# A change to a kernel

A Trainium2 kernel in raw Bass. Each change is traced through the code before it is run; then its result is given, and at the end why.

## The inputs

From the reference program:

~~~python
D_MODEL = 1024
BATCH = 1
SEQ = 512
DEPTH = 1
MIX_WIDTH = D_MODEL
ATTN_WIDTH = MIX_WIDTH // 2
POOL_WIDTH = MIX_WIDTH - ATTN_WIDTH
N_DIFF_HEADS = 4
DIFF_HEAD_DIM = ATTN_WIDTH // (2 * N_DIFF_HEADS)
DIFF_VALUE_DIM = 2 * DIFF_HEAD_DIM
ROT_DIM = DIFF_HEAD_DIM // 4
ROPE_THETA = 500000.0
Q_BLOCK = 128
POOL_WINDOWS = (2, 4, 8, 16)
N_POOL_GROUPS = len(POOL_WINDOWS)
POOL_GROUP_DIM = POOL_WIDTH // N_POOL_GROUPS
IN_COLS = 3 * ATTN_WIDTH + POOL_WIDTH
N_EXPERT_GROUPS = 4
EXPERTS_PER_GROUP = 8
N_EXPERTS = N_EXPERT_GROUPS * EXPERTS_PER_GROUP
TOP_K_IN_GROUP = 2
D_EXPERT = D_MODEL // 2
MOE_BLOCK = 128
RMS_EPS = 1e-6
N_MOD = 6
DEPTH_2 = 2
F32 = jnp.float32
GDN_HEADS = 6
GDN_DK = 64
GDN_DV = 64
GDN_CONV = 5
GDN_CHUNK = 64
GDN_QK_W = GDN_HEADS * GDN_DK
GDN_W = GDN_HEADS * GDN_DV
GDN_QKV_W = 2 * GDN_QK_W + GDN_W
MLA_HEADS = 6
MLA_NOPE = 64
MLA_ROPE = 32
MLA_V = 64
MLA_Q_RANK = 192
MLA_KV_RANK = 128
MLA_QBLOCK = 128
ROPE_THETA_2 = 10000.0
RWKV_HEADS = 4
def setup_inputs(seed=0):
    out = dict(first_inputs(seed))
    for name, value in second_inputs(seed + 1).items():
        if name != "x":
            out[name + "_2"] = value
    return out
def setup_inputs(seed=0):
    import zlib
    import numpy as np
    out = dict(_drawn_inputs(seed))
    spreads = {}
    factors = {'norm1_g': 8.0,
     'lambda_q1': 64.0,
     'lambda_k1': 7.563,
     'lambda_q2': 5.569,
     'lambda_k2': 8.0,
     'subln_g': 8.0,
     'pool_scale': 3.464,
     'norm2_g': 7.787,
     'b_router_group': 8.0,
     'b_router_expert': 8.0,
     'gdn_norm_g_2': 6.115,
     'mla_q_norm_g_2': 8.0,
     'mla_kv_norm_g_2': 8.0,
     'rwkv_w2_2': 3.186,
     'rwkv_a0_2': 3.741,
     'rwkv_k_k_2': 6.19,
     'rwkv_k_a_2': 5.74,
     'rwkv_ln_g_2': 6.559,
     'rwkv_ln_b_2': 7.101,
     'final_norm_g_2': 8.146}
    for name, (base, spread) in spreads.items():
        noise = np.random.default_rng([zlib.crc32(name.encode()), seed]).standard_normal(out[name].shape)
        drawn = base * np.exp(spread * noise) if base else spread * noise
        out[name] = jnp.asarray(drawn.astype(out[name].dtype))
    for name, factor in factors.items():
        out[name] = (out[name] * factor).astype(out[name].dtype)
    return out
~~~

## The kernel

This version passes the check below. Parts that the changes do not touch are left out, as marked.

~~~python
from contextlib import ExitStack
import numpy as np
import concourse.bass as bass
from concourse import mybir
F32 = mybir.dt.float32
I32 = mybir.dt.int32
U32 = mybir.dt.uint32
ALU = mybir.AluOpType
ACT = mybir.ActivationFunctionType
AX = mybir.AxisListType
P = 128
T = 512
D = 1024
KD = D // P
TT = T // P
UNIT = 4096
SLOTS = 6
EPS = 1e-6
HEADS, HD = 4, 64
N_EXP, FE = 32, 512
# ... lines 21 to 24 left out
N_BLK = N_EXP + N_MORE
# ... lines 26 to 40 left out
N_CN = _cols(CN, [("ident", 128), ("ones", 128), ("blk", 128), ("rotA", 128), ("cosA", 512), ("sinA", 512),
# ... lines 42 to 60 left out
def take(eng, sem, value=1):
    eng.wait_ge(sem, value)
    eng.sem_clear(sem)
class Count:
    def __init__(self, eng, sem):
        self.eng, self.sem, self.n = eng, sem, 0
# ... lines 67 to 74 left out
        self.eng, self.sem, self.n = eng, sem, 0
# ... lines 76 to 89 left out
def build(nc, xT_d, par1, row1, cn, invcnt, w_ada, w_in, w_pool, w_out, w_rg, w_re, w_gate, w_up, w_down,
          w2, out):
    ctx = ExitStack()
    with ctx:
# ... lines 94 to 96 left out
        def sem(name):
            if name not in sems:
                sems[name] = ctx.enter_context(nc.semaphore(name))
            return sems[name]
# ... lines 101 to 110 left out
        first_only = ("silu_c", "raw_ready", "v_ready", "u_ready", "qk_ready", "mix_ready", "x_mixed", "router_loaded",
                      "pool_w_loaded", "scores_done", "pooled", "params_loaded", "choices_full", "h_stored", "h_ready",
                      "x_loaded", "y_stored", "routed", "y_summed")
# ... lines 114 to 121 left out
        xT = sb("xT", [P, KD, T])
        hT = sb("hT", [P, KD, T])
        ARENA = 39300
        arena = sb("arena", [P, ARENA])
        ring = arena[:, 0:SLOTS * UNIT].rearrange("p (s n) -> p s n", s=SLOTS)
# ... lines 127 to 131 left out
        work = arena[:, SLOTS * UNIT:SLOTS * UNIT + 13000]
        banks = ctx.enter_context(nc.psum_tensor("bank", [P, 8, 512], F32))
        bank = [banks[:, i, :] for i in range(8)]
        for_act = [sem(f"for_act{i}") for i in range(8)]
        for_dve = [sem(f"for_dve{i}") for i in range(8)]
        bank_free = [sem(f"bank_free{i}") for i in range(8)]
        slot_full = [sem(f"slot_full{i}") for i in range(SLOTS)]
        slot_free = [sem(f"slot_free{i}") for i in range(SLOTS)]
# ... lines 140 to 145 left out
        ident, ones, blk = const("ident"), const("ones"), const("blk")
# ... lines 147 to 163 left out
        ar = Area()
        qkT = ar(8, T)
        v_tok = ar(TT, 512)
        u_pad = ar(4, T + 2 * POOL_PAD)
        att0 = ar.at
        raw = ar(2, T)
        rtmp = ar(2, T)
        ar.at = att0
# ... lines 172 to 177 stand in the diff
        sq = sb("sq", [P, 2, T])
        rs = sb("rs", [P, T])
        gs = sb("gs", [P, 2, 8])
        mixT = hT
        lgT = sq[0:36, 0, :]
        pool_w = sb("pool_w", [P, 4, P])
        w_router = sb("w_router", [P, KD, 36])
        stat = small[:, 32:48].rearrange("p (a b) -> p a b", a=2)
# ... lines 186 to 210 left out
        M12, Ms = am(2, TT, N_EXP), am(TT, N_EXP)
        M1, M2 = M12[:, 0], M12[:, 1]
        posn, prod, prod12 = am(TT, N_EXP), am(TT, N_EXP), am(2, TT, N_EXP)
        nblk, ends, base = am(N_EXP), am(N_EXP), am(N_EXP)
        before = am(TT, N_EXP)
        dst_f, more_f = am(2, TT), am(MORE)
        more_t = am(N_MORE, N_EXP)
# ... lines 218 to 231 left out
        out_at = len(units) - 2
        N1 = len(units)
        assert N1 % SLOTS == 0
        def slot(n, k=8):
            return ring[:, n % SLOTS, :].rearrange("p (k n) -> p k n", k=k)
# ... lines 237 to 282 left out
        R_k = [sq[:, d, :].rearrange("p (s t n) -> p s t n", s=2, t=TT) for d in range(2)]
# ... lines 284 to 318 left out
            return r_wa[:, 0, :] if i == 6 else (r_r, r_k, r_v)[i // 2][:, i % 2, :]
        rx = Area(0, arena, 2 * UNIT)
        r_bt, r_kmt = rx(2, 2, T), rx(2, 2, T)
        r_ktok = [rx(TT, P) for _ in range(2)]
        r_BT, r_Bn = [rx(T) for _ in range(2)], [rx(T) for _ in range(2)]
        r_X = [mix[:, 3 + d, :] for d in range(2)]
        la = Area(W0, arena, ARENA)
        m_cq, m_ckv, m_kr, m_tmp = la(2, T), la(1, T), la(1, T), la(2, T)
# ... lines 327 to 332 stand in the diff
        m_gate = la(8, T)
        GATED = (0, 1, 2, 6, 7, 3, 4, 5)
        def sp_second(sp):
            take(sp, sem("go_sp"))
            with sp.Fori(0, LAYERS) as l:
                def unit(n):
                    take(sp, slot_free[n % 2])
# ... lines 340 to 352 stand in the diff
                unit(6)
                take(sp, sem("go_sp"))
                uq = w2["mla_w_uq"][bass.ds(l, 1)]
                sp.dma_start(m_wuq[:, 0, :], uq[:, 0:P, :].rearrange("a k n -> k (a n)")).then_inc(sem("small_w_full"), 16)
                sp.dma_start(m_wuq[0:64, 1, :], uq[:, P:192, :].rearrange("a k n -> k (a n)")).then_inc(sem("small_w_full"), 16)
                sp.dma_start(m_wukv, w2["mla_w_ukv"][bass.ds(l, 1)].rearrange("a k n -> k (a n)")).then_inc(sem("small_w_full"), 16)
                for n in range(7, 10):
                    unit(n)
                take(sp, sem("go_sp"))
            out_tiles = out.rearrange("(k p) t -> p k t", p=P)
            for k in range(KD):
                sp.wait_ge(sem("tiles_full"), k + 1)
# ... lines 365 to 371 stand in the diff
                    if tiles:
                        pe.wait_ge(sem("tiles_full"), k + 1)
                    m = pe.matmul(bank[b][lo:lo + w, :], slot2(n)[:, k, c:c + w], hT[:, k, :], start=(k == 0), stop=(k == KD - 1))
                if tiles:
                    pe.sem_clear(sem("tiles_full"))
                return m
            def ts(t):
# ... lines 379 to 384 left out
            def norm_over_heads(i=0):
                j = i % 2
                take(pe, bank_free[6 + j])
                take(pe, sem(f"sq_full{j}"))
                pe.matmul(bank[6 + j][:, :], blk, sq[:, j, :], start=True, stop=True).then_inc(for_act[6 + j], 1)
# ... lines 390 to 690 left out
            def sumsq_tile(i):
                if i == 0:
                    take(pe, bank_free[1])
                take(pe, sem(f"sq_full{i % 2}"))
                last = i == KD - 1
                pe.matmul(bank[1][:, :], ones, sq[:, i % 2, :], start=(i == 0), stop=last)\
                  .then_inc(for_act[1] if last else sem(f"sq_free{i % 2}"), 1)
            with pe.Fori(0, LAYERS) as l:
                for i in range(9):
# ... lines 700 to 711 left out
                    if 1 <= i < 7:
                        j = i - 1
                        take(pe, bank_free[RS_BANK[j]])
                        take(pe, sem(f"sq_full{j % 2}"))
                        pe.matmul(bank[RS_BANK[j]][:, :], blk, sq[:, j % 2, :], start=True, stop=True).then_inc(sem(f"sq_free{j % 2}"), 1)
                    if i == 6:
# ... lines 718 to 723 left out
                        for f in range(2):
                            m = pe.matmul(bank[2 + 3 * f][:, 64:112], ones[half(f), :], g_g[half(f)].rearrange("p t c -> p (t c)"),
# ... lines 726 to 772 left out
                sumsq(4, 2, 0, rows=[P, 64])
                sumsq(6, 1, 0)
# ... lines 775 to 800 left out
                raw_full.clear()
                for t in range(TT):
                    take(pe, bank_free[6 + t % 2])
                    pe.matmul(bank[6 + t % 2][:, 0:384], m_ckv[:, 0, ts(t)],
                              m_wukv.rearrange("p (h x) -> p h x", h=MH)[:, :, 64:128], start=True, stop=True)\
                      .then_inc(for_act[6 + t % 2], 1)
                gate(6, 6)
                gate(7, 7)
# ... lines 809 to 826 stand in the diff
                            take(pe, bank_free[6 + hp % 2])
                        for kt in range(TT):
                            for e in range(2):
                                m = pe.matmul(bank[6 + hp % 2][64 * e:64 * e + 64, ts(q)],
                                              m_vtok[:, kt, (2 * hp + e) * 64:(2 * hp + e + 1) * 64], m_wT[:, p % 2, e, ts(kt)],
                                              start=(kt == 0), stop=(kt == TT - 1))
                        m.then_inc(for_dve[6 + hp % 2] if q == TT - 1 else sem("turned_used"), 1)
                pe.sem_clear(sem("probs_ready"))
                pe.sem_clear(sem("turned_ready"))
                for m_ in range(8):
                    n, b = 8 + m_ // 4, 4 + m_ % 4
                    if m_ % 4 == 0:
                        take(pe, slot_full[n % 2], 16)
                    take(pe, bank_free[b])
                    for i, k in enumerate(GATED):
                        if m_ == 0:
                            pe.wait_ge(sem("tiles_full"), i + 1)
                        m = pe.matmul(bank[b][:, :], slot2(n)[:, k, (m_ % 4) * P:(m_ % 4 + 1) * P], mix[:, k, :],
                                      start=(i == 0), stop=(i == KD - 1))
# ... lines 846 to 854 stand in the diff
                chain(act.activation(dst, src, func, **kw))
                act.sem_inc(bank_free[b], 1)
            def meet():
                act.sem_inc(sem("act_here"), 1)
                take(act, sem("go_act"))
            def square(src, j, rows=P):
                take(act, sem(f"sq_free{j}"))
                act.activation(sq[0:rows, j, :], src, ACT.Square).then_inc(sem(f"sq_full{j}"), 1)
            def root(b, scale, last=0, eps=eps_col, bias=None):
# ... lines 864 to 867 left out
                act.sem_inc(sem(f"sq_free{last}"), 1)
                kw = {} if bias is None else {"bias": bias}
                act.activation(rs[:], rs[:], ACT.Exp, scale=-0.5, **kw).then_inc(sem("rs_full"), 1)
            def roots(n, src, buf, scale, bias=lambda i: None):
                def logarithm(i):
                    move(6 + i % 2, buf(i), bank[6 + i % 2][:, :], ACT.Ln, bias=eps_col, scale=scale)
                    act.sem_inc(sem(f"sq_free{i % 2}"), 1)
# ... lines 875 to 886 left out
            def squares():
                for i in range(KD):
                    act.wait_ge(sem("x_tiles"), i + 1)
                    square(xT[:, i, :], i % 2)
# ... lines 891 to 908 left out
            with act.Fori(0, LAYERS) as l:
                for i in range(9):
# ... lines 911 to 915 left out
                    if i % 3 == 2:
                        act.sem_inc(slot_free[(i // 3) % 2], 1)
# ... lines 918 to 921 left out
                    if i == 5:
# ... lines 923 to 925 left out
                        act.activation(g_ln, g_ln, ACT.Ln, bias=ones[:, 0:1]).then_inc(sem("func_full"), 1)
                        for j in range(4):
                            length(j)
                    if i == 6:
                        for j in range(4, 6):
                            act.wait_ge(sem(f"sq_free{j % 2}"), 1)
# ... lines 932 to 984 left out
                act.sem_inc(slot_free[0], 1)
                norm_in.wait()
                for i in range(2):
                    take(act, sem(f"sq_free{i}"))
                    act.activation(sq[:, i, :], r_k[:, i, :], ACT.Square, scale=par2("k_k", i)).then_inc(sem(f"sq_full{i}"), 1)
# ... lines 990 to 994 left out
                for i in range(2):
                    move(6 + i, r_X[i], bank[6 + i][:, :], ACT.Ln, bias=eps_col, scale=1.0)
                    act.sem_inc(sem(f"sq_free{i}"), 1)
# ... lines 998 to 1031 left out
                act.sem_inc(slot_free[1], 1)
# ... lines 1033 to 1066 left out
                def length_out(i):
                    move(6 + i % 2, g_rs_out[:, i, :], bank[6 + i % 2][:, :], ACT.Ln, bias=eps_col, scale=1.0 / 64)
                    act.sem_inc(sem(f"sq_free{i % 2}"), 1)
# ... lines 1070 to 1083 left out
                for i in range(2):
                    move(6 + i, r_kr[:, 0, i, 0], bank[6 + i][:, :], ACT.Ln, bias=const2("eps_ln"), scale=1.0 / 64)
                    act.sem_inc(sem(f"sq_free{i}"), 1)
# ... lines 1087 to 1097 left out
                act.sem_inc(slot_free[1], 1)
# ... lines 1099 to 1101 left out
                move(4, m_tmp[:, 0, :], bank[4][:, :], ACT.Ln, bias=eps_col, scale=1.0 / 192)
                act.sem_inc(sem("sq_free1"), 1)
                square(m_ckv[:, 0, :], 0)
                move(6, m_tmp[:, 1, :], bank[6][:, :], ACT.Ln, bias=eps_col, scale=1.0 / 128)
                act.sem_inc(sem("sq_free0"), 1)
                exponentials(2, lambda i: m_tmp[:, i, :])
                def gate(i, b):
                    move(b, m_gate[:, i, :], bank[b][:, :], ACT.Silu)
                    act.sem_inc(sem("gate_full"), 1)
                    if i % 4 == 3:
                        act.sem_inc(slot_free[(6 + i // 4) % 2], 1)
# ... lines 1113 to 1124 left out
                    move(6 + t % 2, m_vtok[:, t, :], bank[6 + t % 2][:, 0:384])
                gate(6, 6)
                gate(7, 7)
                n = MH * TT
                for i in range(n + 4):
                    if i < n:
                        act.wait_ge(sem("maxima_ready"), i + 1)
                        chain(act.activation(m_pr[:, i % 4, :], bank[i % 4][:, :], ACT.Exp, bias=m_st[:, i % 4, 0:1],
# ... lines 1133 to 1140 stand in the diff
                        act.sem_inc(sem("turned_ready"), 1)
                act.sem_clear(sem("maxima_ready"))
                take(act, sem("turned_used"), n // 2)
# ... lines 1144 to 1149 stand in the diff
            def meet():
                pool.sem_inc(sem("pool_here"), 1)
                take(pool, sem("go_pool"))
            meet()
            with pool.Fori(0, LAYERS) as l:
                take(pool, sem("tok_full"), 2)
                for ht in range(3):
                    for d in range(2):
# ... lines 1158 to 1177 left out
                        chain(pool.tensor_tensor(KM, KM, r_k[:, ct, :], ALU.mult))
                    chain(pool.tensor_tensor(r_bon[ct], r_kmt[:, ct, 0], r_kmt[:, ct, 1], ALU.add))
                    for e in range(2):
                        chain(pool.tensor_tensor(r_bt[:, ct, e], r_bt[:, ct, e], r_kk[:, ct, :], ALU.mult))
                        pool.sem_inc(sem("r_km_full"), 1)
                sa_full.clear()
                meet()
                take(pool, sem("kr_full"))
# ... lines 1186 to 1191 stand in the diff
                chain.wait()
                take(dve, sem("act_here"))
                take(dve, sem("pool_here"))
                for name in ("go_act", "go_pool") + (("go_sp",) if sp else ()):
                    dve.sem_inc(sem(name), 1)
            def times_rs(dst, src, col=None):
                take(dve, sem("rs_full"))
                if col is None:
# ... lines 1200 to 1212 left out
            with dve.Fori(0, LAYERS) as l:
# ... lines 1214 to 1496 left out
                chain(dve.scalar_tensor_tensor(m_cq[:, 0, :], m_cq[:, 0, :], par2("qn_g"), m_tmp[:, 0, :], ALU.mult, ALU.mult))
                chain(dve.scalar_tensor_tensor(m_cq[0:64, 1, :], m_cq[0:64, 1, :], par2("qn_g", 1)[0:64], m_tmp[0:64, 0, :], ALU.mult, ALU.mult))
                dve.sem_inc(sem("latent_in_full"), 1)
                take(dve, sem("rs_full"), 2)
                chain(dve.scalar_tensor_tensor(m_ckv[:, 0, :], m_ckv[:, 0, :], par2("kvn_g"), m_tmp[:, 1, :], ALU.mult, ALU.mult))
                dve.sem_inc(sem("latent_in_full"), 1)
                rot = slice(64, 96)
                def rotate(x, b, j):
                    take(dve, for_dve[b])
                    chain(dve.tensor_tensor(m_tmp[rot, j, :], bank[b][rot, :], sinM[rot, :], ALU.mult))
                    dve.sem_inc(bank_free[b], 1)
                    chain(dve.tensor_tensor(x, x, cosM[rot, :], ALU.mult))
                    chain(dve.tensor_tensor(x, x, m_tmp[rot, j, :], ALU.add))
# ... lines 1510 to 1548 left out
                        dve.sem_inc(sem("probs_ready"), 1)
                dve.sem_clear(sem("exps_ready"))
                gated(5, 6)
                for m_ in range(8):
                    b = 4 + m_ % 4
                    take(dve, for_dve[b])
                    chain(dve.tensor_tensor(xT[:, m_, :], xT[:, m_, :], bank[b][:, :], ALU.add))
                    dve.sem_inc(sem("x_tiles"), 1)
# ... lines 1557 to 1563 stand in the diff
                                             ALU.mult).then_inc(sem("tiles_full"), 1)
                chain(dve.memset(small[:, 100:101], 0.0))
                dve.sem_inc(sem("rs_free"), 1)
                dve.sem_inc(sem("par_free"), 1)
                chain.reset()
# ... lines 1569 to 1579 stand in the diff
                    src = w[0].rearrange("(i j) d n -> i j d n", j=1 if e_j is None else 2)
                    src = src[bass.ds(e, 1), 0 if e_j is None else e_j]
                    c = 1 if i < 2 else 2
                    src = src.rearrange("a (c p k) n -> p (a c) (k n)", c=c, p=P)
                    sp.dma_start(slot(ring_at + i, c), src).then_inc(slot_full[ring_at + i], 16)
            with sp.Fori(0, N_EXP // 2) as pair:
                for j in range(2):
                    expert_weights(j, pair, 3 * j)
            sp.wait_ge(sem("routed"), 2)
            n_more = sp.value_load(meta[0:1, N_MORE:MORE], min_val=0, max_val=N_MORE)
            with sp.Fori(0, N_MORE) as m:
                with sp.If(m < n_more):
                    expert = sp.value_load(meta[0:1, bass.ds(m, 1)], min_val=0, max_val=N_EXP - 1)
                    expert_weights(None, expert, 0)
            sp.wait_ge(sem("y_stored"), 1)
            for t in range(TT):
                sp.dma_start(y_tok[:, t], y_d[2 * t * P:2 * (t + 1) * P, :].rearrange("(p k) d -> p k d", k=2))\
                  .then_inc(slot_full[2 + t], 16)
            sp.dma_start(c2, w2["cn"]).then_inc(sem("const2_full"), 16)
            sp_second(sp)
        @block.gpsimd
        def _(pool):
            for b in range(8):
                pool.sem_inc(bank_free[b], 1)
            for s in range(SLOTS):
                pool.sem_inc(slot_free[s], 1)
            for name in ("rs_free",):
                pool.sem_inc(sem(name), 1)
            for j in range(2):
# ... lines 1609 to 1611 left out
                pool.sem_inc(sem(f"sq_free{j}"), 1)
                pool.sem_inc(sem(f"probs_free{j}"), 1)
                pool.sem_inc(sem(f"wgt_free{j}"), 1)
                pool.sem_inc(sem(f"wT_free{j}"), 1)
            pool.memset(u_pad, 0.0).then_inc(sem("pad_zero"), 1)
            pool.wait_ge(sem("scores_done"), 1)
            for g in range(4):
                pool.dma_start(inv_c[:, g, :], invcnt[g:g + 1, :].to_broadcast([P, T])).then_inc(sem("inv_loaded"), 16)
            pchain = Chain(pool, sem("pool_chain"))
            pool.wait_ge(sem("pooled"), 1)
# ... lines 1622 to 1627 stand in the diff
            pool.wait_ge(sem("routed"), 1)
            for k in range(2):
                for t in range(TT):
                    pool.indirect_dma_start(
                        slot_d, bass.IndirectOffsetOnAxis(ap=dest[:, k, t:t + 1], axis=0), rows[:, k, t, :], None,
                        bounds_check=N_BLK * CAP - 1, oob_is_err=False).then_inc(sem("slot_table"), 16)
            pool.wait_ge(sem("slot_table"), 16 + 16 * 2 * TT)
            for c in range(2):
# ... lines 1636 to 1642 left out
            def gather(j, block):
                take(pool, sem(f"x_free{j}"))
                pchain(pool.tensor_copy(cur[j], info_of(block)))
# ... lines 1646 to 1651 left out
            def scatter(j, block):
                pchain(pool.tensor_copy(cur_y[j], info_of(block)))
# ... lines 1654 to 1657 left out
            def scattered(j, number):
                pool.wait_ge(sem("rows_stored"), number * 16)
                pool.sem_inc(sem(f"yb_free{j}"), 1)
# ... lines 1661 to 1668 left out
            pchain.reset()
            with pool.Fori(0, N_EXP // 2 - 2) as pair:
                for j in range(2):
                    gather(j, 2 * pair + 4 + j)
                    scattered(j, 2 * pair + 1 + j)
                    scatter(1 - j, 2 * pair + 1 + j)
                    gathered(j, 2 * pair + 5 + j)
                pchain.reset()
# ... lines 1677 to 1683 stand in the diff
            with pool.Fori(0, N_MORE) as m:
                with pool.If(m < n_more):
                    gather(0, m + N_EXP)
                    gathered(0, m + N_EXP + 1)
# ... lines 1688 to 1697 stand in the diff
                    take(pe, sem(f"sq_full{(n0 + i) % 2}"))
                    r = P if rows is None else rows[i]
                    m = pe.matmul(bank[b][:, :], mat[0:r, :], sq[0:r, (n0 + i) % 2, :], start=(i == 0), stop=(i == tiles - 1))
                    if i < tiles - 1:
                        m.then_inc(sem(f"sq_free{(n0 + i) % 2}"), 1)
                m.then_inc(for_act[b], 1)
            pe.wait_ge(sem("params_loaded"), 16 * 3)
            pe.wait_ge(sem("silu_c"), 1)
            def mod_products(u):
                take(pe, slot_full[ada_at[u] % SLOTS], 16)
# ... lines 1708 to 1717 left out
                    take(pe, bank_free[7])
                for m in range(4):
                    col = 4 * (u % 4) + m
                    mm = pe.matmul(bank[7][:, col:col + 1], mod_rows[:, u % 2, m * P:(m + 1) * P], quarters, start=True, stop=True)
                if u % 4 == 3:
                    mm.then_inc(for_dve[7], 1)
            def mod_pair(n):
                for u in (4 + 2 * n, 5 + 2 * n):
# ... lines 1726 to 1737 stand in the diff
                for m in range(4):
                    i = n * 4 + m
                    b = 2 + i % 2
                    take(pe, bank_free[b])
                    for k in range(KD):
                        if n == 0 and m == 0:
                            pe.wait_ge(sem("h_ready"), k + 1)
                        mm = pe.matmul(bank[b][:, :], slot(s)[:, k, m * P:(m + 1) * P], hT[:, k, :],
# ... lines 1746 to 1754 left out
                pe.sem_inc(slot_free[s], 1)
# ... lines 1756 to 1758 left out
            s = in_at[2] % SLOTS
# ... lines 1760 to 1768 left out
            pe.sem_inc(slot_free[s], 1)
            mod_pair(2)
            s = in_at[3] % SLOTS
# ... lines 1772 to 1780 left out
            pe.sem_inc(slot_free[s], 1)
# ... lines 1782 to 1820 left out
                    values(i - 3)
            for h in range(HEADS):
                sumsq(h % 2, 1, h)
            pe.wait_ge(sem("pool_w_loaded"), 16)
            for g in range(4):
                b = 2 + g % 2
                take(pe, bank_free[b])
                pe.wait_ge(sem("pooled"), g + 1)
# ... lines 1829 to 1839 stand in the diff
                    take(pe, slot_full[s], 16)
                b = 4 + i % 4
                take(pe, bank_free[b])
                for k in range(KD):
# ... lines 1844 to 1855 stand in the diff
                pe.wait_ge(sem("h_ready"), KD + k + 1)
                mm = pe.matmul(bank[0][0:36, :], w_router[:, k, :], hT[:, k, :], start=(k == 0), stop=(k == KD - 1))
            mm.then_inc(for_act[0], 1)
            def turn_h(t):
                for c in range(2):
                    b = 1 + c
                    take(pe, bank_free[b])
                    for k in range(4):
# ... lines 1864 to 1875 left out
            pe.matmul(bank[0][:, 0:TT * N_EXP], const("lt"), chosen, start=True, stop=True)
            pe.matmul(bank[0][:, TT * N_EXP:2 * TT * N_EXP], ones, chosen, start=True, stop=True).then_inc(for_dve[0], 1)
# ... lines 1878 to 1895 left out
            def turn_hidden(j):
                take(pe, sem(f"hid_full{j}"))
                take(pe, bank_free[1])
                for f in range(2):
                    mm = pe.transpose(bank[1][:, f * P:(f + 1) * P], hid[:, j, f:FE // 2:2], ident)
                mm.then_inc(for_dve[1], 1)
            def down(j, ring_at):
                take(pe, slot_full[ring_at + 2], 16)
                take(pe, sem(f"hidT_full{j}"))
                take(pe, bank_free[6 + j])
                for f in range(4):
                    for c in range(2):
                        mm = pe.matmul(bank[6 + j][c * CAP:(c + 1) * CAP, :], hidT[:, j, f % 2, f // 2, :],
                                       slot(ring_at + 2, 4)[:, f, c * HALF:(c + 1) * HALF], start=(f == 0), stop=(f == 3))
                mm.then_inc(for_act[6 + j], 1)
            turn_inputs(0)
            turn_inputs(1)
            gate_up(0, 0)
            with pe.Fori(0, N_EXP // 2 - 1) as pair:
                for j in range(2):
                    gate_up(1 - j, 3 * (1 - j))
# ... lines 1917 to 1926 stand in the diff
                with pe.If(m < n_more):
                    turn_inputs(0)
                    gate_up(0, 0)
                    turn_hidden(0)
                    down(0, 0)
            for d in range(KD + 1):
                b = d % 4
# ... lines 1934 to 1937 left out
                            pe.wait_ge(sem("y_summed"), t + 1)
                        mm = pe.transpose(bank[b][:, t * P:(t + 1) * P], y_tok[:, t, 0, d * P:(d + 1) * P], ident)
                    mm.then_inc(for_dve[b], 1)
                for j in range(2):
                    if d == 0:
                        take(pe, bank_free[4 + j])
                    else:
# ... lines 1945 to 1951 stand in the diff
            act.dma_start(p1[:], par1).then_inc(sem("params_loaded"), 16)
            act.dma_start(c_sb[:], cn).then_inc(sem("params_loaded"), 16)
            act.dma_start(r1[:], row1.to_broadcast([P, N_R1])).then_inc(sem("params_loaded"), 16)
            act.dma_start(pool_w[:], w_pool[0].rearrange("g c d -> c g d")).then_inc(sem("pool_w_loaded"), 16)
            act.dma_start(w_router[:, :, 0:4], w_rg[0].rearrange("(k p) n -> p k n", p=P)).then_inc(sem("router_loaded"), 16)
            act.dma_start(w_router[:, :, 4:36], w_re[0].rearrange("(k p) n -> p k n", p=P)).then_inc(sem("router_loaded"), 16)
            act.wait_ge(sem("params_loaded"), 48)
# ... lines 1959 to 1961 left out
            def squares(src, tiles, n0=0):
                for i in range(tiles):
                    j = (n0 + i) % 2
                    take(act, sem(f"sq_free{j}"))
                    act.activation(sq[:, j, :], src(i), ACT.Square).then_inc(sem(f"sq_full{j}"), 1)
            def inverse_root(b, scale, last=1):
                take(act, for_act[b])
                chain(act.activation(rs[:], bank[b][:, :], ACT.Ln, bias=eps_col, scale=scale))
                act.sem_inc(bank_free[b], 1)
                act.sem_inc(sem(f"sq_free{last}"), 1)
                act.activation(rs[:], rs[:], ACT.Exp, scale=-0.5).then_inc(sem("rs_ready"), 1)
            def mod_moved(u):
                b = 6 * (u % 2)
                take(act, for_act[b])
                chain(act.activation(mod_rows[:, u % 2, :], bank[b][:, :], ACT.Copy))
# ... lines 1977 to 1987 stand in the diff
                act.activation(hT[:, k, :], hT[:, k, :], ACT.Identity, bias=mod[:, k:k + 1]).then_inc(sem("h_ready"), 1)
            for i in range(8):
                b = 2 + i % 2
                take(act, for_act[b])
                if i >= 2:
                    act.wait_ge(sem("qk_ready"), i - 1)
                chain(act.activation(raw[:, i % 2, :], bank[b][:, :], ACT.Copy))
                act.sem_inc(bank_free[b], 1)
                act.sem_inc(sem("raw_ready"), 1)
                if i % 4 == 3:
                    mod_moved(4 + i // 2 - 1)
                    mod_moved(5 + i // 2 - 1)
# ... lines 2000 to 2005 left out
            mod_moved(8)
            mod_moved(9)
# ... lines 2008 to 2014 left out
            mod_moved(10)
            mod_moved(11)
            steps = [(h, q) for h in range(HEADS) for q in range(TT)]
            def exps(i):
                take(act, sem(f"probs_free{i % 2}"))
                for c in range(2):
                    b = 2 * (i % 2) + c
                    take(act, sem(f"max_full{i % 2}{c}"))
                    chain(act.activation(probs[:, i % 2, c, :], bank[b][:, :], ACT.Exp,
# ... lines 2024 to 2051 left out
            rs_head = lambda h: probs[:, h // 2, h % 2, :]
            for h in range(HEADS + 1):
                if h < HEADS:
                    take(act, sem(f"sq_free{h % 2}"))
                    act.activation(sq[:, h % 2, :], mixT[:, h, :], ACT.Square).then_inc(sem(f"sq_full{h % 2}"), 1)
                if h > 0:
# ... lines 2058 to 2061 left out
                    act.sem_inc(sem(f"sq_free{j}"), 1)
            for h in range(HEADS):
                act.activation(rs_head(h), rs_head(h), ACT.Exp, scale=-0.5).then_inc(sem("rs_ready"), 1)
            for g in range(4):
# ... lines 2066 to 2068 left out
                act.sem_inc(sem("mix_ready"), 1)
            act.dma_start(pool_w[:].rearrange("p a b -> p (a b)").bitcast(I32), w2["positions"].to_broadcast([P, T]))\
               .then_inc(sem("const2_full"), 16)
            for i in range(KD):
                act.wait_ge(sem("x_mixed"), i + 1)
                take(act, sem(f"sq_free{i % 2}"))
                act.activation(sq[:, i % 2, :], xT[:, i, :], ACT.Square).then_inc(sem(f"sq_full{i % 2}"), 1)
# ... lines 2076 to 2097 left out
            def gated(j, ring_at):
# ... lines 2099 to 2102 left out
                act.sem_inc(slot_free[ring_at], 1)
                act.sem_inc(sem(f"sg_full{j}"), 1)
            def downed(j, ring_at):
                take(act, sem(f"yb_free{j}"))
                take(act, for_act[6 + j])
                chain(act.activation(Yb[j], bank[6 + j][:, :], ACT.Copy))
                act.sem_inc(bank_free[6 + j], 1)
                act.sem_inc(slot_free[ring_at + 2], 1)
                act.sem_inc(sem(f"y_full{j}"), 1)
            gated(0, 0)
            chain.reset()
            with act.Fori(0, N_EXP // 2 - 1) as pair:
                for j in range(2):
# ... lines 2116 to 2123 stand in the diff
            n_more = act.value_load(meta[0:1, N_MORE:MORE], min_val=0, max_val=N_MORE)
            with act.Fori(0, N_MORE) as m:
                with act.If(m < n_more):
                    gated(0, 0)
                    downed(0, 0)
                    chain.reset()
            act.sem_inc(sem("act_here"), 1)
            for k, table in enumerate((sinM, cosM)):
                chain(act.activation(table[0:QK_M], hT[0:QK_M, 2 + k, :], ACT.Copy))
            for k in range(KD):
                act.wait_ge(sem("x_moe"), k + 1)
                for j, kw in ((0, {}), (1, {"scale": par("final_g", k)})):
                    take(act, sem(f"sq_free{j}"))
                    act.activation(sq[:, j, :], xT[:, k, :], ACT.Square, **kw).then_inc(sem(f"sq_full{j}"), 1)
# ... lines 2138 to 2145 left out
        def _(dve):
# ... lines 2147 to 2166 left out
            def normed(which, n):
                dve.wait_ge(sem("rs_ready"), n)
                for k in range(KD):
                    dve.scalar_tensor_tensor(hT[:, k, :], xT[:, k, :], gs[:, which, k:k + 1], rs[:],
# ... lines 2171 to 2195 left out
            def combine(i):
                take(dve, sem(f"probs_full{i % 2}"))
                st = stat[:, i % 2, :]
                pr = probs[:, i % 2]
# ... lines 2200 to 2212 left out
            for h in range(HEADS):
                dve.wait_ge(sem("rs_ready"), 2 + h)
                dve.scalar_tensor_tensor(mixT[:, h, :], mixT[:, h, :], subln, probs[:, h // 2, h % 2, :], ALU.mult,
                                         ALU.mult).then_inc(sem("mix_ready"), 1)
# ... lines 2217 to 2225 left out
                chain(dve.tensor_tensor(pool_a[:, into, 0:T], src[:, lo:lo + T], inv_c[:, g, :], ALU.mult))
                chain(dve.tensor_tensor(pool_a[:, into, 0:T], pool_a[:, into, 0:T],
                                        u_pad[:, g, POOL_PAD:POOL_PAD + T], ALU.subtract))
                dve.tensor_copy(u_pad[:, g, 0:T], pool_a[:, into, 0:T]).then_inc(sem("pooled"), 1)
                dve.wait_ge(sem("pooled"), g + 1)
            for m in range(8):
                take(dve, for_dve[4 + m % 4])
                chain(dve.scalar_tensor_tensor(xT[:, m, :], bank[4 + m % 4][:, :], mod[:, 16 + m:17 + m], xT[:, m, :],
# ... lines 2234 to 2239 stand in the diff
            chain(dve.tensor_tensor(lg, bank[0][:, 0:TT * 36].rearrange("p (a b) -> p a b", a=TT), bias, ALU.add))
            dve.sem_inc(bank_free[0], 1)
            iota = const("iota").rearrange("p (a b) -> p a b", a=1)
            def first_max(vals, n, hot, mx):
                chain(dve.tensor_reduce(mx, vals, AX.X, ALU.max))
                chain(dve.tensor_tensor(rt_t[:, :, 0:n], vals, mx.to_broadcast([P, TT, n]), ALU.is_lt))
                chain(dve.scalar_tensor_tensor(rt_t[:, :, 0:n], rt_t[:, :, 0:n], 100.0,
# ... lines 2247 to 2283 left out
            chain.mark(dve.tensor_copy(posn, bank[0][:, 0:TT * N_EXP].rearrange("p (t e) -> p t e", t=TT)))
            chain(dve.tensor_copy(before, bank[0][:, TT * N_EXP:2 * TT * N_EXP].rearrange("p (t e) -> p t e", t=TT)))
# ... lines 2286 to 2293 left out
            chain(dve.tensor_tensor_scan(ends, ones[:, 0:N_EXP], nblk, 0.0, ALU.mult, ALU.add))
# ... lines 2295 to 2297 left out
            chain(dve.tensor_scalar(base, base, float(CAP), float((N_EXP - 1) * CAP), ALU.mult, ALU.add))
            over_t = lambda v: v.rearrange("p (o e) -> p o e", o=1).to_broadcast([P, TT, N_EXP])
# ... lines 2300 to 2302 left out
            chain(dve.tensor_tensor(prod12, M12, posn.rearrange("p (o t) e -> p o t e", o=1).to_broadcast([P, 2, TT, N_EXP]), ALU.mult))
# ... lines 2304 to 2306 left out
            m_iota = const("iota")[:, 0:N_MORE].rearrange("p (m o) -> p m o", o=1).to_broadcast([P, N_MORE, N_EXP])
            m_ends = ends.rearrange("p (o e) -> p o e", o=1).to_broadcast([P, N_MORE, N_EXP])
            chain(dve.tensor_tensor(more_t, m_ends, m_iota, ALU.is_le))
            chain(dve.tensor_reduce(more_f[:, 0:N_MORE].rearrange("p (m o) -> p m o", o=1), more_t, AX.X, ALU.add))
            chain(dve.tensor_scalar(more_f[:, 0:N_MORE], more_f[:, 0:N_MORE], float(N_EXP - 1), None, ALU.min))
            chain(dve.tensor_copy(more_f[:, N_MORE:MORE], ends[:, N_EXP - 1:N_EXP]))
# ... lines 2313 to 2338 left out
            def hidden(j, block, ring_at):
# ... lines 2340 to 2345 left out
                dve.sem_inc(slot_free[ring_at + 1], 1)
# ... lines 2347 to 2357 left out
            with dve.Fori(0, N_EXP // 2 - 1) as pair:
# ... lines 2359 to 2364 left out
            hidden(1, N_EXP - 1, 3)
# ... lines 2366 to 2368 left out
            with dve.Fori(0, N_MORE) as m:
                with dve.If(m < n_more):
                    turned(0)
                    hidden(0, m + N_EXP, 0)
# ... lines 2373 to 2378 left out
            for m in range(8):
                take(dve, for_dve[m % 4])
                chain(dve.scalar_tensor_tensor(xT[:, m, :], bank[m % 4][:, :], mod[:, 40 + m:41 + m], xT[:, m, :],
# ... lines 2382 to 2389 left out
            for name in ("go_act", "go_pool", "go_sp"):
# ... lines 2391 to 2400 left out
            for k in range(KD):
                dve.scalar_tensor_tensor(hT[:, k, :], xT[:, k, :], gs[:, 0, k:k + 1], rs[:], ALU.mult, ALU.mult)\
                   .then_inc(sem("tiles_full"), 1)
            dve.wait_ge(sem("rs_full"), 2)
            for k in range(KD):
                chain(dve.scalar_tensor_tensor(xT[:, k, :], xT[:, k, :], par("final_g", k), rs_final, ALU.mult, ALU.mult))
# ... lines 2407 to 2409 left out
def constants():
# ... lines 2411 to 2414 left out
    put("ones", np.ones((P, P), np.float32))
# ... lines 2416 to 2421 left out
    cos, sin = np.ones((P, T), np.float32), np.zeros((P, T), np.float32)
    R = np.zeros((P, P), np.float32)
# ... lines 2424 to 2465 left out
    R = np.zeros((QK_M, QK_M), np.float32)
# ... lines 2467 to 2518 left out
~~~

## The check

Each version is built for the chip and then run in the instruction-level simulator with its race detector on. The run must end, and the outputs must be finite and agree with the reference within bounds. A version can fail by a data race, a semaphore race, a deadlock, NaN or inf, wrong values, a read of memory that it has not written, or a refusal by the build. The simulator fills memory that was never written with NaN and refuses most reads of bytes that still belong to an earlier tile. The race detector takes semaphore waits and drains, with what follows from them, as order. Queue order serves between TensorE's matmuls and transposes, except in the row-tile case below; on another engine it does not order a compute instruction's write after an earlier compute instruction's read, whatever the distance. It also counts as data races, when nothing orders them, two engines on one PSUM bank and 32-partition quadrant, reads included; two matmuls from different row tiles of one tiling mode into one bank and quadrant; and two Pool instructions in which different Q7 cores both read or both write the same 16 partitions, the cores being counted from each operand's start partition. A wait on an engine's compute instruction covers its earlier compute instructions. Most reads of SBUF or PSUM bytes last written under another tensor's name are refused, padding included.

## Change 1, to the kernel above

~~~diff
--- before.py
+++ after.py
@@ -172,6 +172,7 @@
         probs = ar(2, 2, T)
         wgt = ar(2, T)
         wTq = ar(2, T)
+        x_sum = probs[:, 0, 0, :]
         mod_rows = wTq
         inv_c = work[:, 0:4 * T].rearrange("p (a b) -> p a b", a=4)
         pool_a = work[:, 4 * T:4 * T + 2 * (T + 16)].rearrange("p (a b) -> p a b", a=2)
@@ -327,6 +328,7 @@
         m_q, m_k = la(MH, T), la(MH, T)
         m_vtok = la(TT, 384)
         m_pr = la(4, T)
+        m_sum = m_tmp[:, 0, :]
         m_wT = la(2, 2, T)
         m_st = la(4, 4)
         m_wuq, m_wukv = la(2, 576), la(768)
@@ -340,13 +342,14 @@
                     src, c, w = (w_in2, *UNITS2[n]) if n < 8 else (w_out2, 512 * (n - 8), 512)
                     src = src[bass.ds(l, 1), :, c:c + w].rearrange("a (k p) n -> p (a k) n", p=P)
                     sp.dma_start(slot2(n), src).then_inc(slot_full[n % 2], 16)
+                unit(0)
                 take(sp, sem("par_free"))
                 sp.dma_start(p2, w2["par"][bass.ds(l, 1)].rearrange("a p n -> p (a n)")).then_inc(sem("par_full"), 16)
                 sp.dma_start(row2, w2["row"][bass.ds(l, 1), :].to_broadcast([P, 24])).then_inc(sem("par_full"), 16)
                 for lo, name in ((0, "rwkv_w2"), (64, "rwkv_a2")):
                     sp.dma_start(r_w[lo:lo + 64], w2[name][bass.ds(l, 1)].rearrange("a e k n -> k (a e) n"))\
                       .then_inc(sem("small_w_full"), 16)
-                for n in range(5):
+                for n in range(1, 5):
                     unit(n)
                 take(sp, sem("ring_free"))
                 unit(5)
@@ -365,7 +368,7 @@
                 sp.dma_start(out_tiles[:, k, :], hT[:, k, :]).then_inc(sem("out_stored"), 16)
             sp.sem_clear(sem("tiles_full"))
             sp.wait_ge(sem("out_stored"), 16 * KD)
-        def pe_second(pe, sumsq):
+        def pe_second(pe, sumsq, add_lengths):
             def column(b, n, c, w, rows=None, tiles=False):
                 lo = 0 if rows is None else rows
                 for k in range(KD):
@@ -809,18 +812,18 @@
                 take(pe, sem("mla_q_full"), MH)
                 take(pe, sem("mla_k_full"), MH)
                 n = MH * TT
-                for i in range(n + 3):
+                for i in range(n + 4):
                     if i < n:
                         h, q = 2 * (i // 8) + i % 2, (i % 8) // 2
                         take(pe, bank_free[i % 4])
                         pe.matmul(bank[i % 4][:, :], m_q[0:QK_M, h, ts(q)], m_k[0:QK_M, h, :], start=True,
                                   stop=True).then_inc(for_dve[i % 4], 1)
-                    if 2 <= i < n + 2:
-                        j = i - 2
+                    if 3 <= i < n + 3:
+                        j = i - 3
                         pe.wait_ge(sem("probs_ready"), j + 1)
                         to_tokens(4 + j % 2, m_pr[:, j % 4, :])
-                    if i >= 4 and i % 2 == 0:
-                        p = (i - 4) // 2
+                    if i >= 5 and i % 2 == 1:
+                        p = (i - 5) // 2
                         hp, q = p // TT, p % TT
                         pe.wait_ge(sem("turned_ready"), 2 * p + 2)
                         if q == 0:
@@ -846,9 +849,7 @@
                     m.then_inc(for_dve[b], 1)
                     if m_ == 0:
                         pe.sem_clear(sem("tiles_full"))
-                    else:
-                        sumsq_tile(m_ - 1)
-                sumsq_tile(KD - 1)
+                add_lengths(m_sum)
         def act_second(act, chain):
             def move(b, dst, src, func=ACT.Copy, **kw):
                 take(act, for_act[b])
@@ -1133,8 +1134,8 @@
                                              scale=QK_M ** -0.5, accum_out=m_st[:, i % 4, 1:2]))
                         act.sem_inc(bank_free[i % 4], 1)
                         act.sem_inc(sem("exps_ready"), 1)
-                    if 2 <= i < n + 2:
-                        j = i - 2
+                    if 3 <= i < n + 3:
+                        j = i - 3
                         if j >= 4:
                             act.wait_ge(sem("turned_used"), j // 2 - 1)
                         move(4 + j % 2, m_wT[:, (j // 2) % 2, j % 2, :], bank[4 + j % 2][:, :])
@@ -1144,6 +1145,15 @@
                 squares()
                 root(1, 1.0 / D, last=1)
                 chain.reset()
+        def add_squares(pool, chain, total):
+            for i in range(KD - 1):
+                take(pool, sem(f"sq_full{i % 2}"))
+                if i > 0:
+                    chain(pool.tensor_tensor(total, sq[:, 0, :] if i == 1 else total, sq[:, i % 2, :], ALU.add))
+                    pool.sem_inc(sem(f"sq_free{i % 2}"), 1)
+                if i == 1:
+                    pool.sem_inc(sem("sq_free0"), 1)
+            pool.sem_inc(sem("sum_full"), 1)
         def pool_second(pool):
             pool.sem_inc(sem("par_free"), 1)
             chain = Chain(pool, sem("pool_chain"))
@@ -1186,6 +1196,7 @@
                 for h in range(MH):
                     chain(pool.tensor_copy(m_k[64:96, h, :], m_kr[64:96, 0, :]))
                 pool.sem_inc(sem("k_rot_full"), 1)
+                add_squares(pool, chain, m_sum)
                 chain.reset()
         def dve_second(dve, chain):
             def meet(sp=True):
@@ -1557,7 +1568,8 @@
                     dve.sem_inc(bank_free[b], 1)
                     if m_ % 4 == 3:
                         dve.sem_inc(slot_free[(8 + m_ // 4) % 2], 1)
-                dve.sem_inc(sem("go_sp"), 1)
+                    if m_ == 3:
+                        dve.sem_inc(sem("go_sp"), 1)
                 take(dve, sem("rs_full"))
                 for k in range(KD):
                     dve.scalar_tensor_tensor(hT[:, k, :], xT[:, k, :], par2("next_g", k), rs[:], ALU.mult,
@@ -1569,11 +1581,10 @@
         block = ctx.enter_context(nc.Block())
         @block.sync
         def _(sp):
+            sp.dma_start(xT[:], xT_d.rearrange("(k p) t -> p k t", p=P)).then_inc(sem("x_loaded"), 16)
             for n, u in enumerate(units):
                 take(sp, slot_free[n % SLOTS])
                 sp.dma_start(slot(n), u).then_inc(slot_full[n % SLOTS], 16)
-                if n == 0:
-                    sp.dma_start(xT[:], xT_d.rearrange("(k p) t -> p k t", p=P)).then_inc(sem("x_loaded"), 16)
             def expert_weights(e_j, e, ring_at):
                 for i, (w, k) in enumerate(((w_gate, 8), (w_up, 8), (w_down, 4))):
                     take(sp, slot_free[ring_at + i])
@@ -1622,6 +1633,8 @@
             pchain(pool.memset(info, NO_SLOT))
             pool.dma_start(slot_d.rearrange("r c -> (r c)").rearrange("(s n) -> s n", s=P), info.rearrange("p b c -> p (b c)")).then_inc(sem("slot_table"), 16)
             pool.wait_ge(sem("slot_table"), 16)
+            pool.wait_ge(sem("mix_ready"), 8)
+            add_squares(pool, pchain, x_sum)
             pool.wait_ge(sem("h_stored"), 16 * TT)
             for j in range(2):
                 pchain(pool.memset(X[j], 0.0))
@@ -1677,7 +1690,6 @@
             for i in range(N_EXP - 3, N_EXP):
                 scattered((i + 1) % 2, i)
                 scatter(i % 2, i)
-            scattered(1, N_EXP)
             pchain.reset()
             pool.wait_ge(sem("routed"), 2)
             n_more = pool.value_load(meta[0:1, N_MORE:MORE], min_val=0, max_val=N_MORE)
@@ -1688,10 +1700,17 @@
                     scatter(0, m + N_EXP)
                     scattered(0, m + N_EXP + 1)
                     pchain.reset()
+            scattered(1, N_EXP)
             pool.sem_inc(sem("y_stored"), 1)
             pool_second(pool)
         @block.tensor
         def _(pe):
+            def add_lengths(total):
+                take(pe, bank_free[1])
+                take(pe, sem("sum_full"))
+                pe.matmul(bank[1][:, :], ones, total, start=True, stop=False)
+                take(pe, sem(f"sq_full{(KD - 1) % 2}"))
+                pe.matmul(bank[1][:, :], ones, sq[:, (KD - 1) % 2, :], start=False, stop=True).then_inc(for_act[1], 1)
             def sumsq(b, tiles, n0, mat=ones, rows=None):
                 take(pe, bank_free[b])
                 for i in range(tiles):
@@ -1726,12 +1745,12 @@
                     mod_products(u)
                     if u > 4:
                         mod_columns(u - 1)
+            sumsq(1, KD, 0)
             for u in range(4):
                 mod_products(u)
                 if u > 0:
                     mod_columns(u - 1)
             mod_columns(3)
-            sumsq(1, KD, 0)
             for n in range(2):
                 s = in_at[n] % SLOTS
                 take(pe, slot_full[s], 16)
@@ -1829,11 +1848,6 @@
                 pe.matmul(bank[b][:, :], pool_w[:, g, :], u_pad[:, g, 0:T], start=True,
                           stop=True).then_inc(for_act[b], 1)
             pe.wait_ge(sem("mix_ready"), 8)
-            take(pe, bank_free[1])
-            def sumsq_mixed(i):
-                take(pe, sem(f"sq_full{i % 2}"))
-                pe.matmul(bank[1][:, :], ones, sq[:, i % 2, :], start=(i == 0), stop=(i == KD - 1))\
-                  .then_inc(for_act[1] if i == KD - 1 else sem(f"sq_free{i % 2}"), 1)
             for i in range(KD):
                 s = (out_at + i // 4) % SLOTS
                 if i % 4 == 0:
@@ -1844,12 +1858,7 @@
                     mm = pe.matmul(bank[b][:, :], slot(s)[:, k, (i % 4) * P:(i % 4 + 1) * P], mixT[:, k, :],
                                    start=(k == 0), stop=(k == KD - 1))
                 mm.then_inc(for_dve[b], 1)
-                if i >= 1:
-                    sumsq_mixed(i - 1)
-                if i == 4:
-                    pe.sem_inc(slot_free[out_at % SLOTS], 1)
-            sumsq_mixed(KD - 1)
-            pe.sem_inc(slot_free[(out_at + 1) % SLOTS], 1)
+            add_lengths(x_sum)
             pe.wait_ge(sem("router_loaded"), 32)
             take(pe, bank_free[0])
             for k in range(KD):
@@ -1917,10 +1926,11 @@
                     turn_hidden(j)
                     turn_inputs(j)
                     down(j, 3 * j)
+            turn_hidden(0)
+            down(0, 0)
             gate_up(1, 3)
-            for j in range(2):
-                turn_hidden(j)
-                down(j, 3 * j)
+            turn_hidden(1)
+            down(1, 3)
             pe.wait_ge(sem("routed"), 2)
             n_more = pe.value_load(meta[0:1, N_MORE:MORE], min_val=0, max_val=N_MORE)
             with pe.Fori(0, N_MORE) as m:
@@ -1945,7 +1955,7 @@
                         take(pe, sem(f"sq_full{j}"))
                         pe.matmul(bank[4 + j][:, :], ones, sq[:, j, :], start=(d == 1), stop=(d == KD))\
                           .then_inc(for_dve[5] if d == KD and j == 1 else sem(f"sq_free{j}"), 1)
-            pe_second(pe, sumsq)
+            pe_second(pe, sumsq, add_lengths)
         @block.scalar
         def _(act):
             chain = Chain(act, sem("act_chain"))
@@ -1977,11 +1987,11 @@
                 act.sem_inc(bank_free[b], 1)
                 act.sem_inc(slot_free[ada_at[u] % SLOTS], 1)
                 act.sem_inc(sem(f"wT_full{u % 2}"), 1)
-            for u in range(4):
-                mod_moved(u)
             act.wait_ge(sem("x_loaded"), 16)
             squares(lambda i: xT[:, i, :], KD)
             inverse_root(1, 1.0 / D)
+            for u in range(4):
+                mod_moved(u)
             act.wait_ge(sem("mod_ready"), 1)
             for k in range(KD):
                 act.wait_ge(sem("scaled"), k + 1)
@@ -2116,8 +2126,8 @@
                     gated(1 - j, 3 * (1 - j))
                     downed(j, 3 * j)
                 chain.reset()
+            downed(0, 0)
             gated(1, 3)
-            downed(0, 0)
             downed(1, 3)
             chain.reset()
             act.wait_ge(sem("routed"), 2)
@@ -2234,6 +2244,8 @@
                                                ALU.mult, ALU.add))
                 dve.sem_inc(bank_free[4 + m % 4], 1)
                 dve.sem_inc(sem("x_mixed"), 1)
+                if m % 4 == 3:
+                    dve.sem_inc(slot_free[(out_at + m // 4) % SLOTS], 1)
             normed(1, 6)
             take(dve, for_dve[0])
             bias = r1[:, 256:292].rearrange("p (a b) -> p a b", a=1).to_broadcast([P, TT, 36])
~~~

### Trace

1. The hunks, in order.
- `x_sum = probs[:, 0, 0, :]` and `m_sum = m_tmp[:, 0, :]`: new views, no new space.
- SP, second part: `unit(0)` now precedes `take(sp, sem("par_free"))`.
- PE, second part: transposes use `j = i - 3`, value products start at i = 5 on odd i, range is n + 4. Act moves use `j = i - 3`.
- `sumsq_tile` calls give way to `add_lengths(m_sum)`; Pool gains `add_squares`; new semaphore `sum_full`.
- `go_sp` is raised at `m_ == 3`.
- `xT` load goes first on SP.
- Pool: wait `mix_ready` 8, then `add_squares(x_sum)`. `scattered(1, N_EXP)` moves behind the extra blocks.
- PE and Act: first sum of squares goes before the first `mod_products`/`mod_moved`.
- Mixing: `sumsq_mixed` goes; DVE raises `slot_free` of the two output slots.
- Last experts: `turn_hidden(0)`, `down(0, 0)` precede `gate_up(1, 3)`; Act runs `downed(0, 0)` before `gated(1, 3)`.

2. `add_squares` by hand, KD = 8. Trip 0 takes `sq_full0`. Trip 1 takes `sq_full1`, writes total = sq0 + sq1, raises `sq_free1`, then `sq_free0`. Trip 4 takes `sq_full0`, adds, raises `sq_free0`. Trip 6 does the same with buffer 0, then `sum_full` rises. Act's tile 7 takes the `sq_free1` that trip 5 gave. PE takes `sum_full`, multiplies total with `start=True, stop=False`, takes `sq_full1` (tile 7) and closes with `stop=True`. Act's `inverse_root`/`root` returns `sq_free1` by `last=1`. Both free semaphores end at 1, as with the removed code.

3. Can Pool and PE compete for one `sq_full`? Pool's clear of `sq_full1` at trip 5 precedes its `sq_free1`, which precedes Act's tile 7; PE waits only after `sum_full`. Before the sum in the first part, PE's takes for the heads come before the `rs_ready` that DVE needs for its four `mix_ready`, and Pool waits for 8. In the second part Pool passes `take(pool, sem("kr_full"))`. The raising line is left out; the printed data flow puts the key rotation in DVE's rotate phase, behind `take(dve, sem("rs_full"), 2)`, itself behind PE's take in `sumsq(6, 1, 0)`. No later square is printed before `squares()`. The split holds.

4. Who else uses the bytes of `x_sum`? They are `rs_head(0)`, read by DVE in the product that raises `mix_ready`; 8 covers all four DVE products. The next printed use of the attention area follows PE's matmul through `for_act[1]`, Act's `rs_ready`, and `normed(1, 6)`. Where `info` lies is left out, but its DMA was awaited by `slot_table` 16 before the sum begins. Pool's `memset(X[j])` waits for `h_stored`, behind the same chain. `lgT` shares sq buffer 0: Pool's last read goes through `sum_full`, PE and `for_act[0]` to Act's write.

5. `m_sum`: `rotate` writes `m_tmp[rot, j, :]` on DVE. Pool first writes after `sq_full1`, thus after `x_tiles` 2, behind those DVE steps. The write covers 128 partitions, all read by PE. Act's next `move(4, m_tmp[:, 0, :], ...)` follows its own take of `for_act[1]`. Operands are SBUF float32, which Pool may read; the Trainium skill's GPSIMD page bars only PSUM, and none is given. All operands start at partition 0, so each Q7 core keeps to its own 16 partitions. Closed.

6. Does the early `unit(0)` overwrite live weights? Unit 8 sits in slot 0. DVE at `m_ = 3` has taken `for_dve[7]`, so PE's reads of unit 8 are finished; `slot_free[0]` and then `go_sp` rise. SP takes `go_sp`, starts the next layer, takes `slot_free[0]` and writes slot 0 while PE reads unit 9 in slot 1. PE cleared `slot_full[0]` for unit 8 before those matmuls. `p2`, `row2` and `r_w` still wait for `par_free`, raised after DVE's last use of `next_g`. `unit(1)` needs `slot_free[1]` from `m_ = 7`. A second `go_sp` before SP's clear would need the next layer's units, which SP issues after it. No fault.

7. Attention loop, n = 24. Transposes run for i = 3..26, j = 0..23. Products run for odd i = 5..27, p = 0..11. Both counts are complete, and `take(act, sem("turned_used"), n // 2)` still gets 12.
Is `m_pr`, four buffers, overwritten too soon? Exp i writes buffer i % 4, last transposed for j = i − 4. Act moved j = i − 4 in trip i − 1, taking its `for_act`, so exp 4 comes after the move of j = 0. Tight but ordered.

8. Can that loop lock? At PE trip 11, scores need exp 7; transpose 8 needs `probs_ready` 9; product p = 3 needs `turned_ready` 8, thus move 7, in Act's trip 10 after exp 10. So DVE must have delivered maximum 10 before it waits for bank 6 of the first head pair; formerly maximum 9 sufficed. The move of j = 10 waits for `turned_used` 4, so DVE must serve the bank by about exp 13. DVE's loop is left out, so the place of its inner `gated` is not visible. Away from that place, the `turned_used` wait points to an earlier trip: j//2 − 1 comes from a PE trip no later than j + 1. This remains a risk, not a finding.

9. First norm moved ahead: PE takes `bank_free[1]` and `sq_full`; Act waits `x_loaded`, squares, takes `for_act[1]`, then moves banks 0 and 6. Neither needs a `mod` result before the sum. SP loads `xT` first with no wait. Closed.

10. Output slots: DVE's `take(dve, for_dve[7])` at m = 3 and m = 7 covers four tiles of matmul each, so all reads of that slot are done. One increment per slot, as before.

11. Last experts. PE: `turn_hidden(0)` has `hid_full0` from expert 30; `down(0, 0)` waits `hidT_full0`, a DVE copy of bank 1. If DVE reached `hidden(1, N_EXP - 1, 3)` before that copy, it would wait for `gate_up(1, 3)`, now behind `down(0, 0)`, and lock. The copies stand in left-out lines on both sides of the printed `hidden`. The single left-out stretch before it, six lines after the loop head, has room for a copy of buffer 0; nothing printed forces the bad order. Act's `downed(0, 0)` before `gated(1, 3)` matches PE's new order, and `yb_free0` comes from Pool's earlier `scattered`.

12. Later `scattered(1, N_EXP)`: an extra block uses `Yb[0]` and `cur_y[0]`, released by `scattered(0, 31)`. Scatter 31 may still run beside scatter 32. `scattered(0, 33)` waits 33 × 16, the total of both, so neither can satisfy it alone. Do two scatters into one DRAM tensor count as a race? The eight scatters into `slot_d` under `slot_table` are also issued without waits between them, over disjoint rows, and those of `y_d` serve distinct token choices. `y_stored` follows the final wait.

13. Weighing: the riskiest new access is Act's exp into `m_pr[:, i % 4]`, closed by the `for_act` take in `move` for j = i − 4. Every printed path closes. What remains is a possible lock at two left-out DVE places, steps 8 and 11, the latter ranking first because it would be met earlier. The forecast is a pass.

Verdict before the run: it passes the check (chance of passing: 73 in 100).

### Result

The version passed the check. It also gave the right result on a Trainium2 chip.

## Why change 1 passed

A near version failed with a data race:

~~~text
RaceCondition: Single-core race (core 0)
WRITE(arena) without proper synchronization with prior op READ(arena) which is PE instruction #465, but this WRITE is only synchronized with PE instructions through #464. The current op is SDMA packets on HWDGE queue of SP (qSPDynamicHW) engines 0,1,2,3,4,5,6,7,8,9,10,11,12,13,14,15 (#23 on engine 0).
Prior Instruction I-1682 :  PE Matmult out=[dt.float32@bank_set+2560:[[4096, 128], [1, 512]]] in=[dt.float32@hT_set:[[4096, 128], [1, 512]], dt.float32@arena_set+16512:[[39300, 128], [1, 128]]] start_tensor_calc=True stop_tensor_calc=False tile_size=(128, 128) tile_position=(0, 0) 
[cut]
~~~

From that version to this one:

~~~diff
--- before.py
+++ after.py
@@ -362,4 +362,5 @@
                 for n in range(7, 10):
                     unit(n)
+                take(sp, sem("go_sp"))
             out_tiles = out.rearrange("(k p) t -> p k t", p=P)
             for k in range(KD):
@@ -1568,4 +1569,6 @@
                     if m_ % 4 == 3:
                         dve.sem_inc(slot_free[(8 + m_ // 4) % 2], 1)
+                    if m_ == 3:
+                        dve.sem_inc(sem("go_sp"), 1)
                 take(dve, sem("rs_full"))
                 for k in range(KD):
@@ -1856,8 +1859,5 @@
                                    start=(k == 0), stop=(k == KD - 1))
                 mm.then_inc(for_dve[b], 1)
-                if i == 4:
-                    pe.sem_inc(slot_free[out_at % SLOTS], 1)
             add_lengths(x_sum)
-            pe.sem_inc(slot_free[(out_at + 1) % SLOTS], 1)
             pe.wait_ge(sem("router_loaded"), 32)
             take(pe, bank_free[0])
@@ -2245,4 +2245,6 @@
                 dve.sem_inc(bank_free[4 + m % 4], 1)
                 dve.sem_inc(sem("x_mixed"), 1)
+                if m % 4 == 3:
+                    dve.sem_inc(slot_free[(out_at + m // 4) % SLOTS], 1)
             normed(1, 6)
             take(dve, for_dve[0])
~~~

The weak place is the release of the mixing weights' ring slots. In the removed block PE's bare `pe.sem_inc(slot_free[out_at % SLOTS], 1)` at i = 4 stood behind `sumsq_mixed(3)`, whose take of `sq_full1` follows `x_mixed` 4, hence DVE's take of `for_dve[7]`, raised by tile 3's last matmul. With `sumsq_mixed` gone, the near version kept that increment after only `take(pe, bank_free[b])`, b = 4, which proves tile 0 alone.

The message fits: `bank_set+2560` is bank 5, `arena_set+16512` is slot 4, column 128, so #465 is tile 1's first matmul. The order stops at #464, by count likely tile 0's last. The late writer is an SP queue DMA, likely the next weights for slot 4.

Here DVE raises `slot_free[(out_at + m // 4) % SLOTS]` at `m % 4 == 3`, after `take(dve, for_dve[4 + m % 4])`, which is `for_dve[7]`. That semaphore is attached to a matmul with `mm.then_inc`, so tiles 0 to 3 (and 4 to 7) have been read. The PSUM page gives the rule for a trailing nop: its increment is no completion signal, and one attached to the producing instruction is. The message shows the checker treats PE's bare increment alike.

The trace in hindsight. Step 10 decided it: `for_dve[7]` at m = 3 and m = 7 covers four tiles each. It did not say what the removed `sumsq_mixed` had protected, and step 13 ranked `m_pr` as riskier. Step 3 (`kr_full`), step 4 (`info`), step 7 (the DVE share of `turned_used`), step 8 and step 11 rested on left-out lines. The result settles the possible locks of steps 8 and 11 for this run. It settles the neighbouring scatters of step 12 only if an extra block ran, and neither the code nor the result shows whether one did.

To carry over. When a block with a wait is removed before a bare PE semaphore increment that frees a buffer, check which matmul completions the remaining waits prove; release the buffer behind a semaphore attached to its last reader.
